# A change to a kernel

A Trainium2 kernel in raw Bass. Each change is traced through the code before it is run; then its result is given, and at the end why.

## The inputs

From the reference program:

~~~python
D_MODEL = 1024
BATCH = 1
SEQ = 256
DEPTH = 2
DEC_BATCH = 8
DEC_SEQ = 1
PAST_LEN = 2048
PAGE_SIZE = 128
POOL_WIDTH = D_MODEL // 2
POOL_WINDOWS = (2, 4, 8, 16)
POOL_GROUPS = len(POOL_WINDOWS)
POOL_GROUP_DIM = POOL_WIDTH // POOL_GROUPS
POOL_BUF = max(POOL_WINDOWS) - 1
RET_HEADS = 8
RET_HEAD_DIM = 64
RET_WIDTH = RET_HEADS * RET_HEAD_DIM
RET_CHUNK = 128
ROPE_THETA = 10000.0
MIX_WIDTH = POOL_WIDTH + RET_WIDTH
IN_WIDTH = POOL_WIDTH + 4 * RET_WIDTH
D_FF = 2816
N_EXPERTS = 8
TOP_K = 2
D_FF_EXPERT = 1408
N_DENSE = (DEPTH + 1) // 2
N_MOE = DEPTH // 2
PLE_DIM = 256
NORM_EPS = 1e-6
kernel_name = "hymba_pool_retention_moe_step"
_drawn_inputs = setup_inputs
def setup_inputs(seed: int = 0) -> dict:
    key = jax.random.key(seed)
    ks = jax.random.split(key, 24)
    f32 = jnp.float32
    nrm = lambda k, s, sc: jax.random.normal(k, s, f32) * sc
    return {
        "x_prompt": nrm(ks[0], (BATCH, SEQ, D_MODEL), 1.0),
        "x_sample": nrm(ks[1], (DEC_BATCH, DEC_SEQ, D_MODEL), 1.0),
        "state_pool": nrm(ks[2], (DEPTH, DEC_BATCH, POOL_BUF, POOL_WIDTH), 1.0),
        "state_ret": nrm(ks[3], (DEPTH, DEC_BATCH, RET_HEADS, RET_HEAD_DIM, RET_HEAD_DIM), 0.5),
        "p_prompt": nrm(ks[4], (DEPTH, BATCH, SEQ, PLE_DIM), 1.0),
        "p_sample": nrm(ks[5], (DEPTH, DEC_BATCH, DEC_SEQ, PLE_DIM), 1.0),
        "norm1": 1.0 + nrm(ks[6], (DEPTH, D_MODEL), 0.05),
        "w_in": nrm(ks[7], (DEPTH, D_MODEL, IN_WIDTH), D_MODEL ** -0.5),
        "w_pool": nrm(ks[8], (DEPTH, POOL_GROUPS, POOL_GROUP_DIM, POOL_GROUP_DIM), POOL_GROUP_DIM ** -0.5),
        "pool_scale": 1.0 + nrm(ks[9], (DEPTH, POOL_WIDTH), 0.1),
        "w_o": nrm(ks[10], (DEPTH, MIX_WIDTH, D_MODEL), MIX_WIDTH ** -0.5),
        "norm2": 1.0 + nrm(ks[11], (DEPTH, D_MODEL), 0.05),
        "ffn_w_gate": nrm(ks[12], (N_DENSE, D_MODEL, D_FF), D_MODEL ** -0.5),
        "ffn_w_up": nrm(ks[13], (N_DENSE, D_MODEL, D_FF), D_MODEL ** -0.5),
        "ffn_w_down": nrm(ks[14], (N_DENSE, D_FF, D_MODEL), D_FF ** -0.5),
        "moe_router": nrm(ks[15], (N_MOE, D_MODEL, N_EXPERTS), D_MODEL ** -0.5),
        "moe_w_gate": nrm(ks[16], (N_MOE, N_EXPERTS, D_MODEL, D_FF_EXPERT), D_MODEL ** -0.5),
        "moe_w_up": nrm(ks[17], (N_MOE, N_EXPERTS, D_MODEL, D_FF_EXPERT), D_MODEL ** -0.5),
        "moe_w_down": nrm(ks[18], (N_MOE, N_EXPERTS, D_FF_EXPERT, D_MODEL), D_FF_EXPERT ** -0.5),
        "w_ple": nrm(ks[19], (DEPTH, PLE_DIM, D_MODEL), PLE_DIM ** -0.5),
        "w_ple_gate": nrm(ks[20], (DEPTH, D_MODEL, D_MODEL), D_MODEL ** -0.5),
        "final_norm": 1.0 + nrm(ks[21], (D_MODEL,), 0.05),
    }
def setup_inputs(seed=0):
    import zlib
    import numpy as np
    out = dict(_drawn_inputs(seed))
    spreads = {}
    factors = {}
    for name, (base, spread) in spreads.items():
        noise = np.random.default_rng([zlib.crc32(name.encode()), seed]).standard_normal(out[name].shape)
        drawn = base * np.exp(spread * noise) if base else spread * noise
        out[name] = __import__('jax').numpy.asarray(drawn.astype(out[name].dtype))
    for name, factor in factors.items():
        out[name] = (out[name] * factor).astype(out[name].dtype)
    return out
~~~

## The kernel

This version passes the check below. Parts that the changes do not touch are left out, as marked.

~~~python
from contextlib import ExitStack
import numpy as np
import concourse.bass as bass
from concourse import mybir
F32 = mybir.dt.float32
F32R = mybir.dt.float32r
I32 = mybir.dt.int32
ALU = mybir.AluOpType
ACT = mybir.ActivationFunctionType
AX_X = mybir.AxisListType.X
P = 128
D = 1024
DC = D // P
NP = 256
NS = 8
T = NP + NS
DEPTH = 2
POOL_W = 512
PC = POOL_W // P
WINDOWS = (2, 4, 8, 16)
BUF = 15
HEADS, HD = 8, 64
RC = 512 // P
FF = 2816
NE = 8
# ... lines 26 to 29 left out
CAP = 96
CH = 128
STEPS = ((0, 512), (512, 512), (1024, 384))
PAD = 16
# ... lines 34 to 61 left out
    half = HD // 2
# ... lines 63 to 136 left out
U_MIX, A_MIX, F_MIX = [0], [0], [0]
# ... lines 138 to 172 left out
def ring(sizes, room, fresh=-1):
    at, taken, out = 0, [], []
    for k, n in enumerate(sizes):
        if at + n > room or k == fresh:
            at = 0
        last = max((i for i, (a, b) in enumerate(taken) if a < at + n and at < b), default=-1)
# ... lines 179 to 202 left out
def chunk_table():
# ... lines 204 to 210 left out
    for l in range(DEPTH):
        for j in range(len(W_IN)):
            unit(U_MIX[l] + j, [A_MIX[l] + 2 * j, A_MIX[l] + 2 * j + 1])
# ... lines 214 to 223 left out
SQUARES_AT = {1: 0, 3: 8, 4: 16, 6: 24}
GAIN = {0: 0, 1: 2, 3: 1}
NORM_STAGE = {(0, "norm2"): 1, (1, "norm1"): 3, (2, "norm1"): 6}
NORM_ORDER = {(0, "norm1"): 0} | {k: i + 1 for i, k in enumerate(NORM_STAGE)}
# ... lines 228 to 235 stand in the diff
TOKEN_ORDER = (0, 2, 4, 1, 3, 5)
LANES = {"o0": 2, "o1": 2, "S": 2, "va": RC}
SIDE, FULL = {}, {}
_at = _full = 0
for _l in range(DEPTH):
    for _group in AFTER + [LAST[_l]]:
        for _s in _group:
            SIDE[_l, _s] = _at
            _at += 1
            _full += LANES.get(_s, 1)
            FULL[_l, _s] = _full
    for _s, _last in [("sc00", "sc01"), ("sc10", "sc11")] + [(f"rb{_c}", f"rb{RC - 1}") for _c in range(RC)]:
        FULL[_l, _s] = FULL[_l, _last]
SIDE[DEPTH, "norm1"] = _at
FULL[DEPTH, "norm1"] = _full + 1
# ... lines 251 to 269 left out
def program(nc, t):
    with ExitStack() as ctx:
        at = [16512]
        def place(name, shape, dt=F32, offset=None):
            n = 4 * int(np.prod(shape[1:]))
            if offset is None:
                offset = at[0]
                at[0] += (n + 31) // 32 * 32
            return nc.alloc_sbuf_tensor_at(name, list(shape), dt, offset=offset)
        def sem(name):
            return ctx.enter_context(nc.semaphore(name))
# ... lines 281 to 286 left out
        x_at, ple_at = at[0], at[0] + 8 * DC * T
# ... lines 288 to 292 left out
        pscale = place("pscale", [P, DEPTH, PC])
# ... lines 294 to 298 left out
        arena = at[0]
        qk = place("qk", [P, 2, RC, T])
        first = place("first", [P, DC, T], F32, arena)
        wsum_at = at[0]
        wsum = place("wsum", [P, PC, PAD + T])
        v = place("v", [P, RC, T], F32, wsum_at)
        sg = place("sg", [P, RC, T])
        upad = place("upad", [P, PC, PAD + T])
        sbd = place("sbd", [P, RC, P])
        o = place("o", [P, RC, T])
        S = place("S", [P, NS, RC, HD])
        kv_at = at[0]
        vb = [place("vb0", [P, NS // 2, RC, HD], F32, ple_at), place("vb1", [P, NS // 2, RC, HD])]
        buf = place("buf", [NS * BUF, POOL_W])
        utail = place("utail", [BUF + NS, POOL_W], F32, at[0] - 4 * POOL_W)
# ... lines 314 to 319 stand in the diff
        mh = place("mh", [P, DC, T], F32R)
        ml = place("ml", [P, DC, T], F32R)
        assert at[0] <= 229344, at[0]
        kz = place("kz", [P, 2, 512], F32, mix_at)
# ... lines 324 to 333 stand in the diff
        hv = place("hv", [P, 2, T], F32, mix_at + 8 * T)
        esb = (place("esb0", [P, DC, T], F32, arena), place("esb1", [P, DC, T], F32, x_at + 4 * DC * T))
        sgp = place("sgp", [P, 2, T], F32, arena + 4 * DC * T)
        cur = [arena]
# ... lines 338 to 343 left out
        xg = [place(f"xg{a}", [P, D], F32, arena + 4 * a * D) for a in range(2)]
        xt = place("xt", [P, 3, D], F32, arena + 4 * 3 * D)
# ... lines 346 to 376 left out
        owt = place("owt", [P, 2, EC * P], F32, arena)
        ohid = place("ohid", [P, EC, T], F32, arena + 8 * EC * P)
# ... lines 379 to 382 left out
        hg = place("hg", [P, DC, T], F32, x_at)
        BLK = ((0, P), (1, P), (2, NS))
        bank = [ctx.enter_context(nc.psum_tensor(f"bank{i}", [P, 512], F32)) for i in range(8)]
        raw_landed = [sem(f"raw_landed{i}") for i in range(LANDINGS)]
        hi_ready, lo_ready, unit_used = sem("hi_ready"), sem("lo_ready"), sem("unit_used")
        x_in, gains_in, top_in = [sem(f"x_in{i}") for i in range(4)], sem("gains_in"), sem("top_in")
        first_in, const_in, layer_in = sem("first_in"), sem("const_in"), sem("layer_in")
        first_hi, first_lo, first_sq, first_sums = sem("first_hi"), sem("first_lo"), sem("first_sq"), sem("first_sums")
        still = sem("still")
        pool_kept, state_out, y_out = sem("pool_kept"), sem("state_out"), sem("y_out")
        acc_full, acc_free = sem("acc_full"), sem("acc_free")
        side_full, side_free = sem("side_full"), sem("side_free")
        part_hi, part_lo, sq_ready, ss_added = sem("part_hi"), sem("part_lo"), sem("sq_ready"), sem("ss_added")
# ... lines 396 to 401 stand in the diff
        silu_f, scaled_f, f_hi, f_lo = sem("silu_f"), sem("scaled_f"), sem("f_hi"), sem("f_lo")
        ple_hi, ple_lo, ge_ready, gated = sem("ple_hi"), sem("ple_lo"), sem("ge_ready"), sem("gated")
        upper_ready, moe_zeroed, hg_ready = sem("upper_ready"), sem("moe_zeroed"), sem("hg_ready")
        dm_ready, sig_ready, routed, rowstd = sem("dm_ready"), sem("sig_ready"), sem("routed"), sem("rowstd")
        xt_hi, y_ready, trow_in = sem("xt_hi"), sem("y_ready"), sem("trow_in")
        pick_ready, rgv_ready, rg_full, rg_ready = sem("pick_ready"), sem("rgv_ready"), sem("rg_full"), sem("rg_ready")
        ga_full, xe_hi, xe_lo = sem("ga_full"), sem("xe_hi"), sem("xe_lo")
        sgate_ready, hid_ready = sem("sgate_ready"), sem("hid_ready")
        tr_full, hh_ready, hl_ready = sem("tr_full"), sem("hh_ready"), sem("hl_ready")
        y_hi, y_lo, pickt_ready, sc_full, h_added = sem("y_hi"), sem("y_lo"), sem("pickt_ready"), sem("sc_full"), sem("h_added")
        over_ready = sem("over_ready")
        o_landed = [sem("o_landed0"), sem("o_landed1")]
        o_mean, o_std, o_norm = sem("o_mean"), sem("o_std"), sem("o_norm")
        o_used, o_silu, o_done, o_scaled = sem("o_used"), sem("o_silu"), sem("o_done"), sem("o_scaled")
        xt_out, xg_in, rows_ready = sem("xt_out"), [sem("xg_in0"), sem("xg_in1")], sem("rows_ready")
        sum_clear, sum_added, sum_in = sem("sum_clear"), sem("sum_added"), sem("sum_in")
        xt_free = sem("xt_free")
        swapped, v_out, vb_in = [sem("swapped0"), sem("swapped1")], sem("v_out"), [sem("vb_in0"), sem("vb_in1")]
        kv_ready, sbd_ready = sem("kv_ready"), sem("sbd_ready")
        o_mh, o_ml = sem("o_mh"), sem("o_ml")
        dve_step, pool_step = sem("dve_step"), sem("pool_step")
        def C(name, rows=P):
            a, n = CONST[name]
            return const[0:rows, a:a + n]
# ... lines 426 to 429 left out
        def side_bank(l, name):
            return 7 if name == "over" else 4 + SIDE[l, name] % 4
# ... lines 432 to 451 left out
        def unit_half(x, u, half, at=LOW_AT):
# ... lines 453 to 546 left out
        def _(pe):
# ... lines 548 to 554 left out
            def chunk(at, n, u, k, w, m, xhi, xlo, row_ready=None):
                if at >= 4:
                    pe.wait_ge(acc_free, n - 3)
                out = bank[at % 4][:, 0:T]
# ... lines 559 to 563 left out
                        pe.wait_ge(ready, before + (kc + 1))
                    mm = weights_first(out, H[:, kc, m * P:(m + 1) * P], L[:, kc, m * P:(m + 1) * P],
                                       xhi[:, kc, :], xlo[:, kc, :], kc == 0, kc == k - 1)
                return mm
            def unit_pair(u, n, xhi, xlo, row_ready=None, between=None):
# ... lines 569 to 576 stand in the diff
                L = unit_lo(u).rearrange("p (k w) -> p k w", k=DC)
                for half in range(2):
                    pe.wait_ge(lo_ready if half else first_lo, u + 1)
                    for k in range(4 * half, 4 * half + 4):
                        if u == 0:
# ... lines 582 to 588 left out
                    if u and half == 0:
                        side_step(0, "norm1")
            def two_chunks(u, n, xhi, xlo, before):
# ... lines 592 to 594 left out
                for first_row in (0, 4):
                    for c in range(2):
                        if first_row == 0:
                            pe.wait_ge(acc_free, n + c - 3)
# ... lines 599 to 644 left out
            def logits(chunks):
                i = SIDE[1, "lg"]
                pe.wait_ge(side_free, i - 3)
                for c in chunks:
# ... lines 649 to 659 stand in the diff
                return mm
            def side_step(l, name):
                i = SIDE[l, name]
                if i >= 4:
                    pe.wait_ge(side_free, i - 3)
                b = bank[side_bank(l, name)]
# ... lines 666 to 680 left out
                elif name[:2] in ("kt", "vt"):
                    blk = int(name[2])
                    if name[0] == "k":
                        pe.wait_ge(roped, 2 * (l + 1))
                    else:
                        pe.wait_ge(acc_free, A_MIX[l] + 12)
# ... lines 687 to 689 left out
                elif name == "vs":
                    pe.wait_ge(const_in, 64)
                    pe.wait_ge(acc_free, A_MIX[l] + 12)
# ... lines 693 to 710 left out
                elif name == "S":
                    pe.wait_ge(side_free, SIDE[l, "kt1"] + 1)
                    for blk in range(2):
                        for c in range(RC):
                            for a in range(2):
                                at = (blk * RC + c) * HD
                                d = c * P + a * HD
                                mm = pe.matmul(b[a * HD:(a + 1) * HD, at:at + HD], kz[:, blk, d:d + HD], vrow[:, blk, c, a, :],
                                               start=True, stop=True)
                                if blk and c == RC - 1 and a == 0:
                                    mm.then_inc(side_full, 1)
                elif name in ("o0", "o1"):
                    blk = int(name[1])
                    pe.wait_ge(side_free, max(SIDE[l, f"sc{blk}1"], SIDE[l, f"vt{blk}"]) + 1)
# ... lines 725 to 727 left out
                    for c in range(RC):
                        for a in range(2):
                            mm = pe.matmul(b[a * HD:(a + 1) * HD, c * CH:(c + 1) * CH], vrow[:, blk, c, a, :], sc[:, a, c, :],
                                           start=True, stop=not blk)
                            if not blk and c == RC - 1 and a == 0:
                                mm.then_inc(side_full, 1)
                        if blk:
                            for a in range(2):
                                own = slice(a * HD, (a + 1) * HD)
                                mm = pe.matmul(b[own, c * CH:(c + 1) * CH], sbd[:, c, own], qxi[:, c, :], start=False, stop=True)
# ... lines 738 to 744 stand in the diff
                        mm = pe.transpose(b[0:BUF + NS, g * P:(g + 1) * P], upad[:, g, PAD + NP - BUF:PAD + T], ident)
                elif name[:2] == "wp":
                    g = int(name[2])
# ... lines 748 to 754 stand in the diff
                    for c in range(RC):
                        mm = pe.matmul(b[c * LANE:(c + 1) * LANE, 0:T], C("hvar"), osq[:, c, :], start=True, stop=True)
                        if c < RC - 1:
                            mm.then_inc(side_full, 1)
                elif name[:2] == "rb":
                    pe.wait_ge(side_free, SIDE[l, "va"] + 1)
                    lane = slice(int(name[2]) * LANE, int(name[2]) * LANE + 2)
                    mm = pe.matmul(b[:, 0:T], hrow[lane, :], rvar[lane, :], start=True, stop=True)
                elif name == "lg":
                    mm = logits(range(4, DC))
                elif name == "lt":
                    pe.wait_ge(side_free, SIDE[1, "lg"] + 1)
# ... lines 767 to 976 left out
            for l in range(DEPTH):
                if l:
                    four_chunks(U_MIX[1], A_MIX[1], PARTS_AT[3], (1, "norm1"), 2)
                for j in range(10):
                    if j > 1:
# ... lines 982 to 988 stand in the diff
                for first_row in (0, PC):
                    for m in range(4):
                        u, n = U_WO[l] + m // 2, A_WO[l] + m
                        H = unit_hi(u).rearrange("p (k w) -> p k w", k=DC)
# ... lines 993 to 995 left out
                        if first_row == 0:
                            pe.wait_ge(acc_free, n - 3)
                        for k in range(first_row, first_row + PC):
                            if k < PC and m == 0:
                                pe.wait_ge(side_free, SIDE[l, f"wp{k}"] + 1)
                            if k >= PC and m == 0:
                                pe.wait_ge(mix_lo, RC * l + k - PC + 1)
                            mm = weights_first(bank[n % 4][:, 0:T], H[:, k, own], L[:, k, own], mh[:, k, :], ml[:, k, :],
# ... lines 1004 to 1010 stand in the diff
                    unit_pair(U_WO[l] + j, A_WO[l] + 2 * j, mh, ml)
                    if l and j == 2:
                        logits(range(4))
                        for name in ("tr0", "tr2", "tr4"):
                            side_step(1, name)
                if l:
                    for name in LAST[1][3:-1]:
                        if name == "pos":
                            pe.wait_ge(acc_free, A_FF[1])
                            spare_products(4)
                        side_step(1, name)
# ... lines 1022 to 1042 left out
        def _(act):
# ... lines 1044 to 1052 left out
            def part(stage, m):
                dst = xh if stage in GAIN else mh
                scale = gains[:, GAIN[stage], m:m + 1] if stage in GAIN else 1.0
# ... lines 1056 to 1073 left out
            def token_hi(i):
                j, half = divmod(i, 2)
                w = BLK[j][1]
                act.wait_ge(side_full, FULL[1, f"tr{i}"])
                if j == 2:
                    act.wait_ge(moe_zeroed, 2)
                act.activation(xth[0:w, j, half * 512:(half + 1) * 512], bank[side_bank(1, f"tr{i}")][0:w, :],
                               ACT.Copy).then_inc(xt_hi, 1)
            def gate(l, m):
                n = A_PLE[l] + 8 + m
                chunk_full(act, n)
                if DC * l + m >= 2:
                    act.wait_ge(ge_ready, DC * l + m - 1)
                act.activation(sgp[:, m % 2, :], bank[n % 4][:, 0:T], ACT.Sigmoid).then_inc(acc_free, 1)
            def norm(l, name):
                act.wait_ge(first_in, 16)
# ... lines 1090 to 1095 stand in the diff
                    for i, (kind, c, w, a, _) in enumerate(PART):
                        hi(n.unit + i + AHEAD)
                        if i + half == 0:
                            norm(0, "norm2")
                        for m in range(w):
                            if kind == "gate":
                                act.wait_ge(acc_free, n.chunk + (a + m + 1))
                                act.activation(tg[:, m, :], tg[:, m, :], ACT.Silu).then_inc(silu_f, 1)
                            elif kind == "up":
                                act.wait_ge(acc_free, n.chunk + (a + m + 1))
                                act.activation(fh[:, c + m, :], hv[:, m, :], ACT.Copy).then_inc(f_hi, 1)
# ... lines 1107 to 1109 left out
            def gathered(p, i, b):
                act.wait_ge(ga_full, STEPS_IN * p + i + 1)
                if p == 0:
                    act.activation(xeh[:, 2 * i:2 * i + 2, :, :].rearrange("p c a s -> p (c a s)"), b[:, 0:4 * CAP],
                                   ACT.Copy).then_inc(xe_hi, 1)
                else:
                    act.activation(xeh[:, i % 2 * 4:i % 2 * 4 + 4, i // 2, :],
                                   b[:, 0:4 * CAP].rearrange("p (c s) -> p c s", c=4), ACT.Copy).then_inc(xe_hi, 1)
            def hid_hi(e, s, b):
                n = STEPS[s][1] // P
                at = hid_slot(e, 4 * s)
                act.wait_ge(tr_full, hid_turn(e, s) + 1)
                act.activation(hh[:, at:at + n, :].rearrange("p c s -> p (c s)"), b[:, 0:n * CAP],
                               ACT.Copy).then_inc(hh_ready, 1)
            def silu_gate(e):
                act.wait_ge(rg_ready, e // 2 + 1)
                act.wait_ge(unit_used, U_FF[1] + MOE_AT["gu", e] + GU_UNITS - 2)
                for s, (lo, n) in enumerate(STEPS):
                    act.activation(hid[0:CAP, lo:lo + n], bank[s][0:CAP, 0:n], ACT.Silu,
                                   scale=rgs[0:CAP, e // 2 % 2, e % 2, 0:1]).then_inc(sgate_ready, 1)
            def y_out_hi(e):
# ... lines 1131 to 1134 left out
                for half in range(2):
                    act.activation(dst[0:CAP, half * 512:(half + 1) * 512], bank[y_bank(e) + half][0:CAP, :], ACT.Copy,
                                   scale=rgs[0:CAP, e // 2 % 2, e % 2, 1 + e:2 + e]).then_inc(y_hi, 1)
            def experts():
# ... lines 1139 to 1165 left out
                for m in range(DC + 3):
                    if m < DC:
                        chunk_full(act, A_PLE[1] + m)
                        act.activation(esb[1][:, m, :], bank[(A_PLE[1] + m) % 4][:, 0:T], ACT.Copy).then_inc(acc_free, 1)
# ... lines 1170 to 1172 left out
            def hi_half(u, half):
                act.wait_ge(raw_landed[LANDING[u]] if u or half else top_in, 16)
                act.activation(unit_half(whi, u, half, HIGH_AT), unit_half(raw, u, half),
                               ACT.Copy).then_inc(hi_ready if half else first_hi, 1)
# ... lines 1177 to 1180 left out
            act.activation(rstd[0:1, 0:1], sq[0:1, 0, 0:1], ACT.Sqrt)
# ... lines 1182 to 1191 left out
            for l in range(DEPTH):
                for j in range(10):
                    ahead(U_MIX[l] + j)
                    if j == 0:
                        norm(l, "norm1")
                    if j == 7:
                        act.wait_ge(layer_in, 64 * (l + 1))
# ... lines 1199 to 1216 stand in the diff
                    act.wait_ge(side_free, SIDE[l, f"rb{c}"] + 1)
                    act.activation(mh[:, PC + c, :], og[:, c, :], ACT.Copy).then_inc(mix_hi, 1)
                act.wait_ge(s_ready, 2 * (l + 1))
                act.activation(ph[:, :, :].rearrange("p a n -> p (a n)"), pin[:, :, :].rearrange("p a n -> p (a n)"),
                               ACT.Copy).then_inc(ple_hi, 1)
                for j in range(4):
# ... lines 1223 to 1227 left out
                    if l and j == 2:
                        act.wait_ge(state_out, 128)
                        act.activation(upperr[:, :], C("upper"), ACT.Copy).then_inc(upper_ready, 1)
# ... lines 1231 to 1234 left out
                if l:
                    for i in (1, 3, 5):
                        token_hi(i)
                    act.wait_ge(side_full, FULL[1, "rt"])
                    act.wait_ge(moe_zeroed, 5)
                    b = bank[side_bank(1, "rt")]
                    act.activation(rs[:, 0:2], b[:, 0:2], ACT.Sqrt, bias=C("eps")).then_inc(rowstd, 1)
                    act.activation(rs[0:NS, 2:3], b[0:NS, 2:3], ACT.Sqrt, bias=C("eps", NS)).then_inc(rowstd, 1)
                    experts()
                    act.wait_ge(side_free, SIDE_MOE)
                    with act.If(act.value_load(flag[0:1, 0:1], min_val=0, max_val=2 * T) > 0):
                        act.wait_ge(o_mean, 1)
                        act.activation(rstd[:, :], bank[3][:, 0:T], ACT.Sqrt, bias=C("eps")).then_inc(o_std, 1)
# ... lines 1248 to 1273 left out
        def _(dve):
            steps = 0
            def step(ins):
                nonlocal steps
                steps += 1
                ins.then_inc(dve_step, 1)
                dve.wait_ge(dve_step, steps)
# ... lines 1281 to 1295 left out
            def feed_forward():
                for half in range(2):
                    n = Count(half)
                    for i, (kind, c, w, a, full) in enumerate(PART):
# ... lines 1300 to 1302 left out
                        for m in range(w):
# ... lines 1304 to 1308 left out
                            if kind == "gate":
                                dve.tensor_tensor(tg[:, m, :], b, rstd[:, :], ALU.mult).then_inc(acc_free, 1)
                            elif kind == "up":
                                dve.wait_ge(scaled_f, n.hidden + (c + m + 1))
                                dve.tensor_tensor(hv[:, m, :], b, tg[:, m, :], ALU.mult).then_inc(acc_free, 1)
                            else:
                                dve.tensor_tensor(h[:, c, :], h[:, c, :], b, ALU.add).then_inc(acc_free, 1)
# ... lines 1316 to 1320 left out
            def side(l, name):
                dve.wait_ge(side_full, FULL[l, name])
                return bank[side_bank(l, name)]
            def side_step(l, name):
                if name in ("norm1", "norm2"):
                    dve.wait_ge(std_ready, NORM_ORDER[l, name] + 1)
                    dve.reciprocal(rstd[:, :], rstd[:, :]).then_inc(side_free, 1)
                    dve.wait_ge(side_free, SIDE[l, name] + 1)
                    return
                b = side(l, name)
                if name[:2] == "kt":
                    last = dve.tensor_tensor(kz[:, int(name[2]), :].rearrange("p (a d) -> p a d", a=HEADS),
                                             b[:, :].rearrange("p (a d) -> p a d", a=HEADS),
                                             C("zeta").unsqueeze(2).to_broadcast([P, HEADS, HD]), ALU.mult)
                elif name[:2] == "vt":
                    last = dve.tensor_copy(vrow[:, int(name[2]), :, :, :].rearrange("p c a e -> p (c a e)"), b[:, :])
# ... lines 1337 to 1342 stand in the diff
                    hp = int(name[3])
                    last = dve.tensor_tensor(sc[:, hp, :, :], b[:, :].rearrange("p (c n) -> p c n", c=RC),
                                             decay[:, hp, :, :], ALU.mult)
                elif name == "win":
                    dve.wait_ge(acc_free, A_MIX[l] + 16)
                    last = dve.tensor_tensor(wsum[:, :, PAD + NP:], b[:, 0:PC * NS].rearrange("p (g s) -> p g s", g=PC),
                                             upad[:, :, PAD + NP:], ALU.add)
                elif name == "S":
                    dve.wait_ge(zeroed, 4 * (l + 1))
                    half = RC * HD
                    first_half = b[:, 0:half].rearrange("p (c e) -> p c e", c=RC)
                    for hp in range(2):
                        rows = slice(hp * HD, (hp + 1) * HD)
                        last = dve.tensor_copy(sbd[rows, :, rows], first_half[rows, :, :])
                    last.then_inc(sbd_ready, 1)
                    step(dve.tensor_tensor(s2[:, :, :], first_half, C("gchunk").unsqueeze(2).to_broadcast([P, RC, HD]), ALU.mult))
                    last = dve.tensor_tensor(s2[:, :, :], s2[:, :, :], b[:, half:2 * half].rearrange("p (c e) -> p c e", c=RC),
                                             ALU.add)
                elif name in ("o0", "o1"):
                    a = int(name[1]) * CH
                    last = dve.tensor_copy(o[:, :, a:a + CH], b[:, :].rearrange("p (c n) -> p c n", c=RC))
                elif name == "qS":
# ... lines 1365 to 1370 stand in the diff
                    g = int(name[2])
                    dve.wait_ge(mix_hi, 8 * l + g + 1)
                    last = dve.scalar_tensor_tensor(out=ml[:, g, :], in0=b[:, 0:T], scalar=pscale[:, l, g:g + 1],
                                                    in1=mh[:, g, :].bitcast(F32), op0=ALU.mult, op1=ALU.subtract)
# ... lines 1375 to 1381 stand in the diff
                    last = dve.reciprocal(rvar[:, :], rvar[:, :])
                elif name[:2] == "rb":
                    c = int(name[2])
                    dve.wait_ge(og_ready, RC * l + c + 1)
                    dve.tensor_tensor(og[:, c, :], og[:, c, :], b[:, 0:T], ALU.mult).then_inc(side_free, 1)
# ... lines 1387 to 1389 left out
                last.then_inc(side_free, 1)
            def rope(l, a):
                qs = (sg, o)[a]
                dve.wait_ge(swapped[a], 64 * (l + 1))
                step(dve.tensor_tensor(qs[:, :, :], qs[:, :, :], C("sin").unsqueeze(1).to_broadcast([P, RC, T]), ALU.mult))
                dve.wait_ge(cosed, 2 * l + a + 1)
                dve.tensor_tensor(qk[:, a, :, :], qk[:, a, :, :], qs[:, :, :], ALU.add).then_inc(roped, 1)
            def mix_part(l, c):
                dve.wait_ge(mix_hi, 8 * l + PC + c + 1)
                dve.tensor_tensor(ml[:, PC + c, :], og[:, c, :], mh[:, PC + c, :].bitcast(F32),
                                  ALU.subtract).then_inc(mix_lo, 1)
            def z_chunk(l, c):
                n = A_MIX[l] + c
                chunk_full(dve, n)
                part, i = divmod(c, 4)
                dst = (qk[:, 0, i, :], qk[:, 1, i, :], v[:, i, :], upad[:, i, PAD:PAD + T], sg[:, i, :])[part]
                if part == 1:
                    dve.scalar_tensor_tensor(out=dst, in0=bank[n % 4][:, 0:T], scalar=float(HD) ** -0.5, in1=rstd[:, :],
                                             op0=ALU.mult, op1=ALU.mult).then_inc(acc_free, 1)
                else:
                    dve.tensor_tensor(dst, bank[n % 4][:, 0:T], rstd[:, :], ALU.mult).then_inc(acc_free, 1)
            def pool_diff(l, g):
                dve.wait_ge(wsummed, PC * l + g + 1)
                dve.wait_ge(side_free, SIDE[l, "win"] + 1)
                early = C("early").rearrange("p (g n) -> p g n", g=PC)[:, g, :]
                step(dve.tensor_tensor(wsum[:, g, PAD:2 * PAD], wsum[:, g, PAD:2 * PAD], early, ALU.mult))
                dve.scalar_tensor_tensor(out=wsum[:, g, PAD:], in0=wsum[:, g, PAD:], scalar=1.0 / WINDOWS[g],
                                         in1=upad[:, g, PAD:], op0=ALU.mult, op1=ALU.subtract).then_inc(d_ready, 1)
# ... lines 1418 to 1445 left out
            def route():
# ... lines 1447 to 1450 left out
                for j, w in BLK:
                    last = dve.tensor_copy(r["lg"][0:w, j, :], b[0:w, j * NE:(j + 1) * NE])
# ... lines 1453 to 1526 left out
            def hid_lo(e, s, b):
                n = STEPS[s][1] // P
                at = hid_slot(e, 4 * s)
# ... lines 1530 to 1603 left out
            def over_expert(e):
                dve.tensor_copy(ocol[:, :].unsqueeze(2), r["over"][:, :, bass.ds(e, 1)]).then_inc(o_done, 1)
                dve.wait_ge(o_used, e * OVER_PE + 1)
                dve.tensor_copy(orow[:, :], bank[2][:, 0:T]).then_inc(o_done, 1)
                for i in range(EC):
                    dve.wait_ge(o_silu, e * EC + (i + 1))
                    dve.tensor_tensor(ohid[:, i, :], osg[:, :], bank[1][:, 0:T], ALU.mult).then_inc(o_done, 1)
                for m in range(DC):
                    dve.wait_ge(o_used, e * OVER_PE + (EC + m + 2))
                    dve.tensor_tensor(osg[:, :], bank[0][:, 0:T], orow[:, :], ALU.mult).then_inc(o_scaled, 1)
                    dve.wait_ge(o_scaled, e * DC + (m + 1))
                    dve.tensor_tensor(h[:, m, :], h[:, m, :], osg[:, :], ALU.add).then_inc(o_done, 1)
# ... lines 1616 to 1623 left out
                    lo_half(0, 1)
            for half in range(2):
                lo_half(1, half)
            for l in range(DEPTH):
                for j in range(10):
# ... lines 1629 to 1643 stand in the diff
                    if j == 6:
                        dve.tensor_tensor(qxi[:, :, :], qk[:, 0, :, CH:2 * CH], xi, ALU.mult).then_inc(qxi_ready, 1)
                for name in AFTER[10]:
                    side_step(l, name)
                mix_part(l, RC - 1)
                dve.wait_ge(ple_hi, l + 1)
                dve.tensor_tensor(pl[:, :, :], pin[:, :, :], ph[:, :, :].bitcast(F32), ALU.subtract).then_inc(ple_lo, 1)
                for j in range(4):
                    if l and j < 3:
                        ahead(U_WO[l] + j)
                    for m in (2 * j, 2 * j + 1):
# ... lines 1655 to 1657 left out
                        if l:
                            dve.wait_ge(acc_free, A_WO[1] + m + 1)
                            dve.tensor_scalar(hg[:, m, :], h[:, m, :], gains[:, 3, m:m + 1], None, ALU.mult).then_inc(hg_ready, 1)
# ... lines 1661 to 1708 left out
        def _(pool):
            steps = 0
            def step(ins):
                nonlocal steps
                steps += 1
                ins.then_inc(pool_step, 1)
                pool.wait_ge(pool_step, steps)
# ... lines 1716 to 1768 left out
            for m in range(0, DC, 2):
                if m >= 4:
                    pool.wait_ge(first_sq, m // 2 * 2 - 3)
                pool.tensor_tensor(first[:, m, :], first[:, m, :], first[:, m + 1, :], ALU.add).then_inc(first_sums, 1)
            for l in range(DEPTH):
# ... lines 1774 to 1781 left out
                for a in range(2):
                    pool.wait_ge(acc_free, A_MIX[l] + 4 * a + 4)
                    qs = (sg, o)[a]
                    for row in range(0, P, 32):
                        other = row + 32 if row % HD == 0 else row - 32
                        pool.dma_start(qs[row:row + 32, :, :].rearrange("p c n -> p (c n)"),
                                       qk[other:other + 32, a, :, :].rearrange("p c n -> p (c n)")).then_inc(swapped[a], 16)
                    if a == 1:
                        pool.dma_start(S[:, :, :, :], t["state_ret"][l]).then_inc(layer_in, 16)
# ... lines 1791 to 1794 left out
                for a in range(2):
                    pool.wait_ge(swapped[a], 64 * (l + 1))
                    pool.tensor_tensor(qk[:, a, :, :], qk[:, a, :, :], C("cos").unsqueeze(1).to_broadcast([P, RC, T]),
                                       ALU.mult).then_inc(cosed, 1)
                pool.wait_ge(roped, 2 * l + 1)
                pool.wait_ge(zeroed, 4 * (l + 1))
                pool.wait_ge(cosed, 2 * (l + 1))
                for a in range(2):
# ... lines 1803 to 1808 stand in the diff
                pool.wait_ge(v_out, 32 * (l + 1))
                for half in range(2):
                    for a in range(2):
                        pool.dma_start(vb[half][a * HD:(a + 1) * HD, :, :, :].rearrange("p s c e -> p (s c e)"),
                                       v_rows[a, 4 * half:4 * half + 4].rearrange("s x -> (s x)").partition_broadcast(HD)
                                       ).then_inc(vb_in[half], 16)
                pool.wait_ge(side_full, FULL[l, "vt1"])
                wtmp = sq[:, :, :].rearrange("p a n -> p (a n)")
                pool.wait_ge(acc_free, A_MIX[l] + 16)
                for g in range(PC):
                    src, width = upad[:, g, :], 1
                    to_tmp = g % 2 == 1
                    while width < WINDOWS[g]:
                        dst = wtmp if to_tmp else wsum[:, g, :]
                        a = 2 * width - 1
                        ins = pool.tensor_tensor(dst[:, a:PAD + NP], src[:, a:PAD + NP], src[:, a - width:PAD + NP - width],
                                                 ALU.add)
                        width *= 2
                        if width == WINDOWS[g]:
                            ins.then_inc(wsummed, 1)
                            pool.wait_ge(wsummed, PC * l + g + 1)
# ... lines 1830 to 1842 stand in the diff
                pool.dma_start(t["new_ret_prompt"][l, 0].rearrange("(c a) d e -> (a d) c e", a=2), s2[:, :, :]).then_inc(state_out, 16)
                pool.wait_ge(s_ready, 2 * (l + 1))
                pool.dma_start(t["new_ret_sample"][l], S[:, :, :, :]).then_inc(state_out, 16)
                pool.wait_ge(side_free, SIDE[l, "tail"] + 1)
                pool.dma_start(t["new_pool_prompt"][l, 0], utail[0:BUF, :]).then_inc(state_out, 16)
# ... lines 1848 to 1854 stand in the diff
                    pool.wait_ge(ple_lo, 2)
                    pool.memset(xth[:, 2, :].bitcast(F32), 0.0).then_inc(moe_zeroed, 1)
                    pool.memset(xtl[:, 2, :].bitcast(F32), 0.0).then_inc(moe_zeroed, 1)
                    pool.memset(onesr[:, :].bitcast(F32), 1.0).then_inc(moe_zeroed, 1)
                    pool.memset(r["lg"][:, :, :], 0.0).then_inc(moe_zeroed, 1)
# ... lines 1860 to 1862 left out
                if l == 0:
                    pool.dma_start(summed[0:T, :], t["zeros"]).then_inc(sum_clear, 16)
                    pool.wait_ge(side_free, SIDE[0, "norm2"] + 1)
# ... lines 1866 to 1872 left out
_OUTS = {"y": [P, DC, T], "new_pool_prompt": [DEPTH, 1, BUF, POOL_W],
         "new_ret_prompt": [DEPTH, 1, HEADS, HD, HD], "new_pool_sample": [DEPTH, NS, BUF, POOL_W],
# ... lines 1875 to 1924 left out
~~~

## The check

Each version is built for the chip and then run in the instruction-level simulator with its race detector on. The run must end, and the outputs must be finite and agree with the reference within bounds. A version can fail by a data race, a semaphore race, a deadlock, NaN or inf, wrong values, a read of memory that it has not written, or a refusal by the build. The simulator fills memory that was never written with NaN and refuses most reads of bytes that still belong to an earlier tile.

## Change 1, to the kernel above

~~~diff
--- before.py
+++ after.py
@@ -228,8 +228,8 @@
 AFTER = [["norm1"], [], [], [], [], [],
          ["vs", "vt0", "vt1"],
          ["sc00", "sc01", "kt0", "kt1", "win", "o0", "sc10", "sc11"],
-         ["S", "tail", "o1"],
-         ["qS"] + [f"mu{c}" for c in range(RC)] + ["wp0", "wp1", "wp2", "wp3"],
+         ["S", "tail", "qS", "qk", "o1"],
+         [f"mu{c}" for c in range(RC)] + ["wp0", "wp1", "wp2", "wp3"],
          ["va"] + [f"rb{c}" for c in range(RC)]]
 ROPE_AFTER = {4: 0, 5: 1}
 LAST = (["norm2"], ["tr0", "tr2", "tr4", "lg", "tr1", "lt", "tr3", "tr5", "rt", "pos", "over"])
@@ -314,6 +314,8 @@
         s2 = place("s2", [P, RC, HD])
         vs2 = place("vs2", [64, RC, HD])
         qm = place("qm", [P, NS, RC, 2])
+        vsm, qkp, qkv = (place(n, [P, RC, NS]) for n in ("vsm", "qkp", "qkv"))
+        warm = place("warm", [1, 1])
         wpool = place("wpool", [P, PC, P])
         pin = place("pin", [P, 2, T])
         mix_at = at[0]
@@ -324,10 +326,10 @@
         vrow = place("vrow", [P, 2, RC, 2, HD], F32, mix_at + 4096)
         sc = place("sc", [P, 2, RC, CH], F32, mix_at + 4096 + 4096)
         qxi = place("qxi", [P, RC, CH], F32, mix_at + 4096 + 4096 + 4096)
-        oc = place("oc", [P, RC, T], F32, x_at)
-        osq = place("osq", [P, RC, T], F32, x_at + 4 * RC * T)
-        og = place("og", [P, RC, T], F32, x_at + 8 * RC * T)
-        rvar = place("rvar", [P, T], F32, x_at + 12 * RC * T)
+        oc = place("oc", [P, RC, T], F32, mix_at + 4 * RC * T)
+        osq = place("osq", [P, RC, T], F32, mix_at + 12 * RC * T)
+        og = place("og", [P, RC, T], F32, arena)
+        rvar = place("rvar", [P, T], F32, x_at)
         fh = place("fh", [P, EC, T], F32R, arena)
         fl = place("fl", [P, EC, T], F32R, arena + 4 * EC * T)
         tg = place("tg", [P, 2, T], F32, mix_at)
@@ -396,6 +398,7 @@
         std_ready = sem("std_ready")
         zeroed, cosed, roped, silu_g = sem("zeroed"), sem("cosed"), sem("roped"), sem("silu_g")
         s_decayed, s_ready, qm_ready = sem("s_decayed"), sem("s_ready"), sem("qm_ready")
+        qkp_ready, vsm_ready = sem("qkp_ready"), sem("vsm_ready")
         qxi_ready, wsummed, d_ready = sem("qxi_ready"), sem("wsummed"), sem("d_ready")
         osq_ready, og_ready, stdv_ready = sem("osq_ready"), sem("og_ready"), sem("stdv_ready")
         mix_hi, mix_lo = sem("mix_hi"), sem("mix_lo")
@@ -569,8 +572,8 @@
                 pe.wait_ge(lo_ready, u + 1)
                 chunk(n, n, u, DC, 256, 0, xhi, xlo, row_ready).then_inc(acc_full, 1)
                 if between is not None:
-                    pe.wait_ge(side_free, SIDE[between, "qS"] - 3)
-                    state_products(between, 0)
+                    for name in AFTER[9]:
+                        side_step(between, name)
                 chunk(n + 1, n + 1, u, DC, 256, 1, xhi, xlo).then_inc(unit_used, 1)
             def first_pair(u):
                 H = unit_hi(u).rearrange("p (k w) -> p k w", k=DC)
@@ -649,11 +652,10 @@
                     pe.wait_ge(hg_ready, c + 1)
                     mm = pe.matmul(bank[4 + i % 4][0:NE, 0:T], wr[:, c, :], hg[:, c, :], start=(c == 0), stop=(c == DC - 1))
                 return mm
-            def state_products(l, half):
-                pe.wait_ge(s_ready, 2 * l + half + 1)
+            def state_products(l, b):
+                pe.wait_ge(s_decayed, RC * (l + 1))
                 pe.wait_ge(qm_ready, 2 * (l + 1))
-                b = bank[side_bank(l, "qS")]
-                for s in range(4 * half, 4 * half + 4):
+                for s in range(NS):
                     for c in range(RC):
                         a = 2 * (s * RC + c)
                         mm = pe.matmul(b[0:HD, a:a + 2], S[:, s, c, :], qm[:, s, c, :], start=True, stop=True)
@@ -738,7 +740,10 @@
                                 if c == RC - 1 and a == 0:
                                     mm.then_inc(side_full, 1)
                 elif name == "qS":
-                    mm = state_products(l, 1)
+                    mm = state_products(l, b)
+                elif name == "qk":
+                    pe.wait_ge(qkp_ready, l + 1)
+                    mm = pe.matmul(b[:, 0:RC * NS], C("hmean"), qkp[:, :, :].rearrange("p c s -> p (c s)"), start=True, stop=True)
                 elif name == "tail":
                     pe.wait_ge(acc_free, A_MIX[l] + 16)
                     for g in range(PC):
@@ -748,7 +753,7 @@
                     pe.wait_ge(d_ready, PC * l + g + 1)
                     mm = pe.matmul(b[:, 0:T], wpool[:, g, :], wsum[:, g, PAD:PAD + T], start=True, stop=True)
                 elif name[:2] == "mu":
-                    pe.wait_ge(side_free, SIDE[l, "qS"] + 1)
+                    pe.wait_ge(side_free, SIDE[l, "o1"] + 1)
                     mm = pe.matmul(b[:, 0:T], C("hmean"), o[:, int(name[2]), :], start=True, stop=True)
                 elif name == "va":
                     pe.wait_ge(osq_ready, RC * (l + 1))
@@ -982,7 +987,7 @@
                         unit_pair(U_MIX[l] + j, A_MIX[l] + 2 * j, xh, xl, between=l if j == 9 else None)
                     elif l == 0:
                         first_pair(j)
-                    for name in AFTER[j]:
+                    for name in AFTER[j] if j < 9 else ():
                         if name not in ("norm1", "sc01", "sc11"):
                             side_step(l, name)
                 side_step(l, "va")
@@ -1004,7 +1009,7 @@
                                                k == 0, k == DC - 1)
                         if first_row:
                             mm.then_inc(acc_full if m % 2 == 0 else unit_used, 1)
-                        elif m == 1:
+                        elif m == 2:
                             for c in range(RC):
                                 side_step(l, f"rb{c}")
                 for j in range(2, 4):
@@ -1090,6 +1095,9 @@
                 act.wait_ge(side_full, FULL[l, name])
                 i = SIDE[l, name] % 4
                 act.activation(rstd[:, :], bank[4 + i][:, 0:T], ACT.Sqrt, bias=C("eps")).then_inc(std_ready, 1)
+            def silu_g_part(l, c):
+                act.wait_ge(acc_free, A_MIX[l] + 16 + c + 1)
+                act.activation(sg[:, c, :], sg[:, c, :], ACT.Silu).then_inc(silu_g, 1)
             def feed_forward():
                 for half in range(2):
                     n = Count(half)
@@ -1199,18 +1207,27 @@
                         for c in range(RC):
                             act.activation(S[:, :, c, :], S[:, :, c, :], ACT.Copy,
                                            scale=C("gamma")[:, c:c + 1]).then_inc(s_decayed, 1)
-                    if j >= 8:
-                        for c in range(2 * (j - 8), 2 * (j - 8) + 2):
-                            act.wait_ge(acc_free, A_MIX[l] + 16 + c + 1)
-                            act.activation(sg[:, c, :], sg[:, c, :], ACT.Silu).then_inc(silu_g, 1)
+                    if j == 8:
+                        silu_g_part(l, 0)
+                        silu_g_part(l, 1)
+                for half in range(2):
+                    act.wait_ge(vb_in[half], 32 * (l + 1))
+                    act.wait_ge(roped, 2 * (l + 1))
+                    for b in range(NS // 2):
+                        for c in range(RC):
+                            at = NP + NS // 2 * half + b
+                            ins = act.activation(vb[half][:, b, c, :], vb[half][:, b, c, :], ACT.Copy, scale=qk[:, 1, c, at:at + 1])
+                    ins.then_inc(kv_ready, 1)
+                silu_g_part(l, 2)
                 for c in range(RC):
                     act.wait_ge(side_free, SIDE[l, f"mu{c}"] + 1)
                     act.activation(osq[:, c, :], oc[:, c, :], ACT.Square).then_inc(osq_ready, 1)
-                act.activation(rvar[0:1, 0:1], C("eps", 1), ACT.Sqrt)
                 for g in range(PC):
                     act.wait_ge(side_full, FULL[l, f"wp{g}"])
                     act.activation(mh[:, g, :], bank[side_bank(l, f"wp{g}")][:, 0:T], ACT.Copy,
                                    scale=pscale[:, l, g:g + 1]).then_inc(mix_hi, 1)
+                silu_g_part(l, 3)
+                act.activation(warm[:, :], C("eps", 1), ACT.Sqrt)
                 act.wait_ge(side_full, FULL[l, "va"])
                 act.activation(rvar[:, :], bank[side_bank(l, "va")][:, 0:T], ACT.Sqrt, bias=C("eps")).then_inc(stdv_ready, 1)
                 for c in range(RC):
@@ -1337,6 +1354,7 @@
                 elif name == "vs":
                     dve.wait_ge(zeroed, 4 * (l + 1))
                     src = b[0:NS, :].rearrange("p (c a e) -> p c a e", c=RC, a=2)
+                    dve.tensor_copy(vsm[:, :, :], v[:, :, NP:T]).then_inc(vsm_ready, 1)
                     dve.tensor_copy(vs2[0:NS, :, :], src[:, :, 0, :])
                     last = dve.tensor_copy(vs2[32:32 + NS, :, :], src[:, :, 1, :])
                 elif name[:2] == "sc":
@@ -1365,6 +1383,12 @@
                     src = b[0:HD, 0:2 * NS * RC].rearrange("p (s c a) -> p a c s", s=NS, c=RC)
                     dve.tensor_copy(o[0:HD, :, NP:T], src[:, 0, :, :])
                     last = dve.tensor_copy(o[HD:P, :, NP:T], src[:, 1, :, :])
+                elif name == "qk":
+                    dve.wait_ge(vsm_ready, l + 1)
+                    step(dve.scalar_tensor_tensor(out=qkv[:, :, :], in0=b[:, 0:RC * NS].rearrange("p (c s) -> p c s", c=RC),
+                                                  scalar=float(HD), in1=vsm[:, :, :], op0=ALU.mult, op1=ALU.mult))
+                    dve.wait_ge(side_free, SIDE[l, "qS"] + 1)
+                    last = dve.tensor_tensor(o[:, :, NP:T], o[:, :, NP:T], qkv[:, :, :], ALU.add)
                 elif name == "tail":
                     last = dve.tensor_copy(utail[:, :], b[0:BUF + NS, :])
                 elif name[:2] == "wp":
@@ -1375,7 +1399,7 @@
                 elif name[:2] == "mu":
                     c = int(name[2])
                     if c == 0:
-                        dve.wait_ge(side_free, SIDE[l, "qS"] + 1)
+                        dve.wait_ge(side_free, SIDE[l, "o1"] + 1)
                     last = dve.tensor_tensor(oc[:, c, :], o[:, c, :], b[:, 0:T], ALU.subtract)
                 elif name == "va":
                     dve.wait_ge(stdv_ready, l + 1)
@@ -1629,15 +1653,18 @@
                     ahead(U_MIX[l] + j)
                     if j == 0:
                         side_step(l, "norm1")
-                    for c in (2 * j, 2 * j + 1):
-                        z_chunk(l, c)
+                    z_chunk(l, 2 * j)
+                    if j < 9:
+                        z_chunk(l, 2 * j + 1)
                     for name in AFTER[j]:
                         if name == "norm1":
                             continue
                         side_step(l, name)
-                    if j == 8:
-                        for g in range(PC):
-                            pool_diff(l, g)
+                        if name == "tail":
+                            for g in range(PC):
+                                pool_diff(l, g)
+                    if j == 9:
+                        z_chunk(l, 2 * j + 1)
                     if j in ROPE_AFTER:
                         dve.wait_ge(const_in, 64)
                         rope(l, ROPE_AFTER[j])
@@ -1803,6 +1830,8 @@
                     rows = slice(a * HD, (a + 1) * HD)
                     pool.tensor_copy(qm[rows, :, :, a], qk[rows, 0, :, NP:T].rearrange("p c s -> p s c")).then_inc(qm_ready, 1)
                     pool.wait_ge(qm_ready, 2 * l + a + 1)
+                pool.wait_ge(roped, 2 * (l + 1))
+                pool.tensor_tensor(qkp[:, :, :], qk[:, 0, :, NP:T], qk[:, 1, :, NP:T], ALU.mult).then_inc(qkp_ready, 1)
                 pool.wait_ge(side_free, SIDE[l, "vs"] + 1)
                 for a in range(2):
                     pool.dma_start(v_rows[a], vs2[32 * a:32 * a + NS, :, :].rearrange("p c e -> p (c e)")).then_inc(v_out, 16)
@@ -1830,13 +1859,9 @@
                         else:
                             step(ins)
                         src, to_tmp = dst, not to_tmp
-                pool.wait_ge(s_decayed, RC * (l + 1))
+                pool.wait_ge(side_full, FULL[l, "qS"])
                 for half in range(2):
                     own = slice(4 * half, 4 * half + 4)
-                    pool.wait_ge(vb_in[half], 32 * (l + 1))
-                    pool.tensor_tensor(vb[half][:, :, :, :], vb[half][:, :, :, :],
-                                       qk[:, 1, :, NP + 4 * half:NP + 4 * half + 4].rearrange("p c s -> p s c")
-                                       .unsqueeze(3).to_broadcast([P, 4, RC, HD]), ALU.mult).then_inc(kv_ready, 1)
                     pool.wait_ge(kv_ready, 2 * l + half + 1)
                     pool.tensor_tensor(S[:, own, :, :], S[:, own, :, :], vb[half][:, :, :, :], ALU.add).then_inc(s_ready, 1)
                 pool.wait_ge(side_free, SIDE[l, "S"] + 1)
@@ -1848,7 +1873,7 @@
                 pool.dma_start(t["new_pool_sample"][l][:, BUF - 1, :], utail[BUF:BUF + NS, :]).then_inc(state_out, 16)
                 for c in range(RC):
                     pool.wait_ge(side_free, SIDE[l, f"mu{c}"] + 1)
-                    pool.wait_ge(silu_g, RC * (l + 1))
+                    pool.wait_ge(silu_g, RC * l + c + 1)
                     pool.tensor_tensor(og[:, c, :], oc[:, c, :], sg[:, c, :], ALU.mult).then_inc(og_ready, 1)
                 if l:
                     pool.wait_ge(state_out, 128)
~~~

### Trace

1. Hunks in order.
   - `AFTER[8]` becomes S, tail, qS, qk, o1, and `AFTER[9]` keeps mu and wp.
   - `vsm`, `qkp`, `qkv` (128 bytes each) and `warm` are added.
   - `oc`, `osq`, `og`, `rvar` move.
   - Semaphores `qkp_ready` and `vsm_ready` are added.
   - PE: `AFTER[9]` runs inside unit 9, `state_products` runs whole on the undecorated decayed S, a "qk" matmul is added, mu waits on o1, and the rb steps move to m == 2.
   - ACT: silu is split, kv products are added, and `warm` replaces the write to `rvar`.
   - DVE: the vsm copy, the qk step, an earlier `pool_diff` and a later chunk 19.
   - Pool: `qkp`, the kv products removed, a new wait on qS, and a per-chunk `silu_g` wait.

2. Numbering. Layer 0 is norm1 0, vs 1, vt0 2, vt1 3, sc00 4, sc01 5, kt0 6, kt1 7, win 8, o0 9, sc10 10, sc11 11, S 12, tail 13, qS 14, qk 15, o1 16, mu 17-20, wp 21-24, va 25, rb 26-29, norm2 30. Layer 1 starts at 31. qS has bank 6, qk bank 7, o1 bank 4. The wait `side_free, i - 3` for o1 is 13, so S (index 12, bank 4) has been read. For rb3 (29, bank 5) it is 26, which is va's release. `FULL` is summed over the same table, so S and o1 keep 2 and va keeps 4, matching the PE increments.

3. Is the algebra the same? Formerly o = q·(gamma S + k v). Now qS uses `S` after `s_decayed` RC*(l+1), giving q·gamma S. `C("hmean")` is applied to q*k and `scalar=float(HD)` turns the mean into a sum, which then multiplies v. k already carries HD^-0.5 from `z_chunk`. Rows of `v` chunk c are (a, e), and the qS rows go to `o[0:HD]` for a = 0 and `o[HD:P]` for a = 1, the same layout. The qk output has 4*8 = 32 columns in (c s) order, read back as (c s). The values agree.

4. Who writes `vsm` before it is read, and is `v` intact? `v` shares bytes with `wsum`. The copy sits in DVE "vs", after `side_full` of vs, which PE raises only after `acc_free` A_MIX+12, so the writes to v are complete. "win" comes later on DVE. Pool's window sums wait `acc_free, A_MIX[l] + 16`, raised by DVE's chunk 15, after the copy on that strict FIFO engine. `vsm_ready` l+1 guards the read.

5. `o` read after write on DVE. The Trainium skill's Vector engine page says the drain does not make such a read safe. The qkv product goes through `step`, and the add waits `side_free, SIDE[l, "qS"] + 1`, raised by the last qS copy. The mu steps wait o1's release, 17, which follows qk's 16. Both PE and DVE's c == 0 carry that wait. No stale read is left.

6. New addresses in the mix region. `mh` is 0..8448 and `ml` 8448..16896. `oc` is 4224..8448, exactly `mh[:, 4:8]`, and `osq` is 12672..16896, exactly `ml[:, 4:8]`. kz is 0..4096, vrow 4096..8192, sc 8192..12288, qxi 12288..14336. Does a PE read of vrow, sc or qxi remain when mu0 writes `oc`? o1 is their last reader, and mu waits for its release. ACT writes mh[0:4] only after mu and wp, so kz is dead too. ACT writes `mh[:, PC + c]` over `oc[:, c]` after rb c is released. That release followed `og_ready` c+1, so pool has read oc[c], and ACT's own Square is covered by ACT's wait for va's `side_full`, which PE raises only after its `osq_ready` wait. DVE writes `ml[:, PC + c]` over `osq[:, c]` after DVE waited for all of va. Both overlays line up chunk by chunk.

7. `og` at arena covers 4224 bytes, qk's q half exactly. Readers of q are PE sc (finished before o1), DVE `qxi` at j = 6, and pool qm and qkp, earlier on pool. ACT's kv reads `qk[:, 1, ...]`, the other half. The og multiply waits on mu's release, behind all of them. The layer-1 memsets wait `ple_lo` 2, which DVE issues after its last `mix_part`.

8. `rvar` at x_at lies on xh chunk 0. PE needs xh until chunk 19. ACT's Sqrt waits va's `side_full`, and va is issued after unit 9 is whole. The former early write `rvar[0:1, 0:1]` would have struck xh, but it now goes to `warm`. Moving `oc`, `osq` and `og` out of x_at is what lets mu run before chunk 19.

9. Deadlock around unit 9? PE: chunk 18, mu, wp, chunk 19. DVE: chunk 18, mu, wp, chunk 19, the same order. DVE wp needs `mix_hi`, which ACT raises after silu part 2 (`acc_free` A_MIX+19, chunk 18) and the Squares. Silu part 3 (A_MIX+20) stands after wp on ACT. PE wp3 waits `side_free` 21, mu3's release. ACT's kv waits only `vb_in` and `roped`, which pool and DVE supply earlier. Pool waits `side_full` of qS, issued at j = 8, then `kv_ready`, with nothing from later PE work. The DVE `pool_diff` needs `wsummed`, which pool finishes before the qS wait. W_O with m = 2 waits A_WO-1, chunk 18. The cycle sought is not there in the printed lines. The body of `ahead` is left out: if the j = 9 conversion waited for unit 9 itself to be used, DVE would block mu. Those lines cannot be judged.

10. The S update. Pool adds kv after `side_full, FULL[l, "qS"]`, so no PE read of S is overtaken, and through PE's wait also after all four decays. ACT fills vb[half] rows b with column NP+4*half+b: 256 to 259, then 260 to 263. Only the last instruction of each half increments `kv_ready`, giving 2l+1 and 2l+2. ACT is strict FIFO, so the others are complete. vb0 lies at the ple area, and ACT's `ple_hi` writes wait `s_ready` 2(l+1). Layer 1's refill of vb follows pool's same `s_ready` wait.

11. Legality. The Copy scale is a [P,1] fp32 operand, as the decay already uses. Pool's `qkp` has only SBUF operands, and DVE's qk takes one PSUM input. The qk matmul is fp32 with 32 columns, inside one bank. PE waits `qkp_ready`.

12. Later banks. LAST[1] begins at 61: lg is 64 (bank 4), whose wait 61 covers rb3 (60). tr0, tr2, tr4 take 5, 6, 7, apart from the open lg group. over is 71, bank 7, whose prior side step is tr3 (67), below its wait of 68. The final norm is 72, now bank 4 instead of 6. The MoE bank code is left out, so any clash there cannot be shown. Growth of 416 bytes against the assert cannot be totalled.

13. Weighing. Every printed write has its guard. The riskiest new access is DVE's `oc` over vrow and sc, closed by `dve.wait_ge(side_free, SIDE[l, "o1"] + 1)`. The left-over doubt is the unseen `ahead` wait and the shifted banks. The forecast is that the version will pass.

Verdict before the run: it passes the check (chance of passing: 80 in 100).

### Result

The version passed the check. It also gave the right result on a Trainium2 chip.

## Why change 1 passed

A near version failed with a data race:

~~~text
RaceCondition: Single-core race (core 0)
WRITE(rvar_95) without proper synchronization with prior op WRITE(rvar_95) which is Activation instruction #81, but this WRITE is only synchronized with Activation instructions through #79.
Prior Instruction I-7531 : ACT Activation out=[dt.float32@rvar_95_set:[[264, 1], [1, 1]]] in=[dt.float32@const_49_set+128:[[2838, 1], [1, 1]], 0, 1, 0] func=ActivationFunctionType.Sqrt 
Current Instruction I-7533 : ACT Activation wait:S[side_full]>=32 out=[dt.float32@rvar_95_set:[[264, 128], [1, 264]]] in=[dt.float32@bank5_set:[[512, 128], [1, 264]], dt.float32@const_49_set+128:[[2838, 128], [1, 1]], 1, 0] func=ActivationFunctionType.Sqrt  update:S[stdv_ready]++1
~~~

From that version to this one:

~~~diff
--- before.py
+++ after.py
@@ -316,4 +316,5 @@
         qm = place("qm", [P, NS, RC, 2])
         vsm, qkp, qkv = (place(n, [P, RC, NS]) for n in ("vsm", "qkp", "qkv"))
+        warm = place("warm", [1, 1])
         wpool = place("wpool", [P, PC, P])
         pin = place("pin", [P, 2, T])
@@ -1227,5 +1228,5 @@
                                    scale=pscale[:, l, g:g + 1]).then_inc(mix_hi, 1)
                 silu_g_part(l, 3)
-                act.activation(rvar[0:1, 0:1], C("eps", 1), ACT.Sqrt)
+                act.activation(warm[:, :], C("eps", 1), ACT.Sqrt)
                 act.wait_ge(side_full, FULL[l, "va"])
                 act.activation(rvar[:, :], bank[side_bank(l, "va")][:, 0:T], ACT.Sqrt, bias=C("eps")).then_inc(stdv_ready, 1)
~~~

The easiest place to break was ACT's table warm-up. The kernel before the change wrote `act.activation(rvar[0:1, 0:1], C("eps", 1), ACT.Sqrt)` before the `wp` loop. The later `mix_hi` increments on ACT followed it and likely reached the va wait through DVE and PE, so the two `rvar` writes were ordered.

The near version kept that target but placed the write after `silu_g_part(l, 3)`, directly before `act.wait_ge(side_full, FULL[l, "va"])`. The message names that pair: I-7531 writes one element of `rvar`, and I-7533 writes all of it after `side_full` >= 32, which recounts as layer 0's va total. The second write is only synchronized with Activation instructions through #79, while the warm-up is #81. The warm-up carries no increment, and no ACT instruction that carries one stands between it and the second write, so no semaphore can cover it by then.

The passing line `act.activation(warm[:, :], C("eps", 1), ACT.Sqrt)` gives it bytes that no other printed line touches.

The rule comes from the message: overlapping writes on ACT need a wait that covers the first, or an explicit drain, between them. The VectorE page warns of same-engine read after write. The near version on a chip: not run.

The larger moves hold too: `oc` over `vrow` and `sc` waits for o1's release, and the S update waits for qS.

The trace in hindsight. The overlays of step 6, the wait order of step 9 and the S update of step 10 carry the pass, and their numbers recount correctly.

Step 8 is incomplete. It credits `warm` only with sparing xh at the old early position. It never asks whether two ACT writes to `rvar` are ordered at the new position, which is what the near version failed on. There `silu_g_part(l, 3)` already waits for chunk 19 to be freed, so xh was not the issue.

Step 8's placement of xh, step 9's `ahead` wait, and step 12's MoE banks and space total rest on left-out lines. The result settles those doubts: the build fits, and no deadlock or bank clash appeared.

To carry over. When a dummy warm-up write moves past the instructions whose increments used to cover it, check that its target is either private or ordered before the next write of the same bytes, even on the same engine.
